# A change to a kernel

A Trainium2 kernel in raw Bass. Each change is traced through the code before it is run; then its result is given, and at the end why.

## The inputs

From the reference program:

~~~python
D_MODEL = 1024
BATCH = 1
SEQ = 256
DEPTH = 1
DEC_BATCH = 1
DEC_SEQ = 1024
PAST_LEN = 256
GRID_W = 64
NA_HEADS = 8
NA_HEAD_DIM = D_MODEL // 16
NA_WIDTH = NA_HEADS * NA_HEAD_DIM
NA_KH = 8
NA_KW = 16
POOL_WINDOWS = (2, 4, 8, 16)
POOL_GROUPS = 4
POOL_WIDTH = D_MODEL // 4
POOL_GROUP_DIM = POOL_WIDTH // POOL_GROUPS
CONV_WIDTH = D_MODEL // 4
CONV_K = 31
N_BRANCH = 3
N_IN = 3 * NA_WIDTH + POOL_WIDTH + 2 * CONV_WIDTH + N_BRANCH * D_MODEL
FFN_HIDDEN = ((8 * D_MODEL + 3 * 256 - 1) // (3 * 256)) * 256
N_MOD = 6
EPS = 1e-6
NEG_INF = -1e30
kernel_name = "hybrid_na_pool_conv_prefix_dit_step"
_drawn_inputs = setup_inputs
def setup_inputs(seed: int = 0) -> dict:
    key = jax.random.key(seed)
    ks = jax.random.split(key, 32)
    def nrm(k, shape, scale):
        return scale * jax.random.normal(k, shape, jnp.float32)
    D = D_MODEL
    kv_shape = (DEC_BATCH, DEPTH, PAST_LEN, NA_HEADS, NA_HEAD_DIM)
    return {
        "x_prompt": nrm(ks[0], (BATCH, SEQ, D), 1.0),
        "x_sample": nrm(ks[1], (DEC_BATCH, DEC_SEQ, D), 1.0),
        "cache_k": nrm(ks[2], kv_shape, 1.0),
        "cache_v": nrm(ks[3], kv_shape, 1.0),
        "c": nrm(ks[4], (DEC_BATCH, D), 1.0),
        "c_ctx": nrm(ks[5], (D,), 1.0),
        "w_mod": nrm(ks[6], (DEPTH, D, N_MOD * D), 0.5 * D ** -0.5),
        "b_mod": nrm(ks[7], (DEPTH, N_MOD * D), 0.02),
        "norm1_g": 1.0 + nrm(ks[8], (DEPTH, D), 0.05),
        "norm2_g": 1.0 + nrm(ks[9], (DEPTH, D), 0.05),
        "w_in": nrm(ks[10], (DEPTH, D, N_IN), D ** -0.5),
        "b_gate": nrm(ks[11], (DEPTH, N_BRANCH * D), 0.02),
        "rpb": nrm(ks[12], (DEPTH, NA_HEADS, 2 * NA_KH - 1, 2 * NA_KW - 1), 0.1),
        "w_oa": nrm(ks[13], (DEPTH, NA_WIDTH, D), NA_WIDTH ** -0.5),
        "w_pool": nrm(ks[14], (DEPTH, POOL_GROUPS, POOL_GROUP_DIM, POOL_GROUP_DIM), POOL_GROUP_DIM ** -0.5),
        "pool_scale": 1.0 + nrm(ks[15], (DEPTH, POOL_WIDTH), 0.05),
        "w_ob": nrm(ks[16], (DEPTH, POOL_WIDTH, D), POOL_WIDTH ** -0.5),
        "w_dw": nrm(ks[17], (DEPTH, CONV_K, CONV_WIDTH), CONV_K ** -0.5),
        "b_dw": nrm(ks[18], (DEPTH, CONV_WIDTH), 0.02),
        "conv_norm_g": 1.0 + nrm(ks[19], (DEPTH, CONV_WIDTH), 0.05),
        "conv_norm_b": nrm(ks[20], (DEPTH, CONV_WIDTH), 0.02),
        "w_oc": nrm(ks[21], (DEPTH, CONV_WIDTH, D), CONV_WIDTH ** -0.5),
        "w_out": nrm(ks[22], (DEPTH, D, D), D ** -0.5),
        "w_gu": nrm(ks[23], (DEPTH, D, 2 * FFN_HIDDEN), D ** -0.5),
        "w_down": nrm(ks[24], (DEPTH, FFN_HIDDEN, D), FFN_HIDDEN ** -0.5),
        "final_g": 1.0 + nrm(ks[25], (D,), 0.05),
    }
def setup_inputs(seed=0):
    import zlib
    import numpy as np
    out = dict(_drawn_inputs(seed))
    spreads = {}
    factors = {'cache_k': 6.071,
     'cache_v': 5.044,
     'norm2_g': 3.706,
     'b_gate': 8.0,
     'rpb': 64.0,
     'pool_scale': 7.856,
     'b_dw': 8.0,
     'conv_norm_g': 8.0,
     'conv_norm_b': 33.991}
    for name, (base, spread) in spreads.items():
        noise = np.random.default_rng([zlib.crc32(name.encode()), seed]).standard_normal(out[name].shape)
        drawn = base * np.exp(spread * noise) if base else spread * noise
        out[name] = __import__('jax').numpy.asarray(drawn.astype(out[name].dtype))
    for name, factor in factors.items():
        out[name] = (out[name] * factor).astype(out[name].dtype)
    return out
~~~

## The kernel

This version passes the check below. Parts that the changes do not touch are left out, as marked.

~~~python
import collections
from contextlib import ExitStack
import numpy as np
import concourse.bass as bass
from concourse import mybir
F32 = mybir.dt.float32
FR = mybir.dt.float32r
ACT = mybir.ActivationFunctionType
ALU = mybir.AluOpType
AX = mybir.AxisListType.X
P = 128
D = 1024
KD = D // P
LAT, CTX, PAST = 1024, 256, 256
T = LAT + CTX
NT = T // P
CHUNKS = ((0, 512), (512, LAT), (LAT, T))
HEADS, DH = 8, 64
NAW = HEADS * DH
KH, KW, GW = 8, 16, 64
ROWS = LAT // GW
# ... lines 22 to 24 left out
HID = 2816
BLOCKS = HID // (2 * P)
EPS = 1e-6
NEG = -1e30
N_IN = 3 * NAW + PW + 2 * CW + 3 * D
P_COL, A_COL, G_COL, GATE_COL = 3 * NAW, 3 * NAW + PW, 3 * NAW + PW + CW, 3 * NAW + PW + 2 * CW
OFF = {}
# ... lines 32 to 37 left out
CB = HALF + LAT + HALF + CTX + HALF
CV = LAT + HALF + CTX
CCTX = LAT + HALF
# ... lines 41 to 56 stand in the diff
    bm = g.cols[:, OFF["b_mod"] + a * KD:OFF["b_mod"] + b * KD]
    g.nc.vector.tensor_tensor(g.mod[:, a * KD:b * KD, :], source.rearrange("p (m j) -> p m j", j=2),
                              bm.rearrange("p (m j) -> p m j", j=1).broadcast_to([P, (b - a) * KD, 2]), ALU.add).then_inc(done, 1)
def mod_gain(g, n, gain, part, done):
    gv = g.cols[:, OFF[gain]:OFF[gain] + KD].rearrange("p (m j) -> p m j", j=1).broadcast_to([P, KD, 2])
    g.nc.vector.scalar_tensor_tensor(g.gain[:, n, :, :], g.mod[:, part * KD:(part + 1) * KD, :], 1.0, gv,
                                     ALU.add, ALU.mult).then_inc(done, 1)
class Pipe:
    def __init__(self, g, ctx):
        nc = g.nc
        sb = lambda name, shape, dt=F32: ctx.enter_context(nc.sbuf_tensor(name, shape, dt))
        sem = lambda name: ctx.enter_context(nc.semaphore(name))
        self.raw = sb("w_raw", [P, KD * P])
        self.hi = sb("w_hi", [P, 2, KD * P], FR)
        self.lo = sb("w_lo", [P, 2, KD * P], FR)
        self.raw_in, self.hi_ready, self.lo_ready = sem("w_raw_in"), sem("w_hi_ready"), sem("w_lo_ready")
PIECES = ((0, 0, 512, 0), (1, 0, 512, 512), (2, 0, CTX, LAT))
def padded(tok, lead, ctx_at):
    return lead + tok if tok < LAT else ctx_at
MIX_COLS = ([G_COL, A_COL, G_COL + P, A_COL + P, P_COL, P_COL + P]
            + [2 * NAW + i * P for i in range(4)] + [NAW + i * P for i in range(4)] + [i * P for i in range(4)])
MIX = len(MIX_COLS)
U_V, U_K, U_Q = 6, 10, 14
U_MEAN, U_VAR, U_POOL = 11, 12, 13
RING = 4
# ... lines 82 to 104 left out
    for part, (w, a) in enumerate(((wh, ah), (wh, al), (wl, ah))):
# ... lines 106 to 113 left out
def front_engines(g, W, held):
    nc = g.nc
    with ExitStack() as ctx:
        signals = []
        def sem(name):
            signals.append(held.enter_context(nc.semaphore(name)))
            return signals[-1]
        sb = lambda name, shape, dt=F32: ctx.enter_context(nc.sbuf_tensor(name, shape, dt))
# ... lines 122 to 126 left out
        late = sb("xT_then_mixers", [P, 2 * CV + 2 * PB + 2 * T + T + T])
        XT = late[:, 0:KD * T].rearrange("p (k t) -> p k t", k=KD)
        at = 0
# ... lines 130 to 133 left out
        conv, summed, evac = (v.rearrange("p (t n) -> p t n", t=2) for v in views[:3])
# ... lines 135 to 148 left out
        vt = sb("vt", [P, NT, P])
# ... lines 150 to 152 left out
        cached_kT = sb("cached_kT", [P, 4, PAST])
        wp = sb("wp", [P, 2, P])
        c_stack = nc.alloc_sbuf_tensor_at("silu_c_stack", [P, KD, P], FR, offset=aligned(nc.sbuf_base))
        mod_acc = sb("mod_acc", [P, 2, 2, 2 * P])
        normed = sb("normed0", [P, 3, CHUNKS[0][1]])
        tok = sb("tok_rstd0", [P, 2, NT])
# ... lines 159 to 165 left out
        ctx_turned, xt_ctx_ready, table_ready = sem("x_ctx_turned"), sem("xt_ctx_ready"), sem("sqrt_table_ready")
# ... lines 167 to 169 left out
        done, a_free, d_free = sem("mix_done"), sem("mix_free_act"), sem("mix_free_dve")
# ... lines 171 to 176 left out
        stored = (sem("evac_stored0"), sem("evac_stored1"))
        tok_stored, ck_stored, branch_stored = g.tok_stored, sem("ck_stored"), sem("mixer_branches_stored")
# ... lines 179 to 185 stand in the diff
        STEPS = 2 * KD
        modp = g.aux[:, 1, 0:2 * 3 * KD]
        banks = g.ps_all[:, 0:2, :]
        ctx_banks = (0, 1, 6, 7)
        RB = (g.ps_all[:, 2, :], g.ps_all[:, 3, :], g.ps_all[:, 5, 0:CTX])
        RB_TILES = ((0, 4), (4, 8), (8, 10))
        rows = g.ps_all[:, 4:8, :].rearrange("p b n -> p (b n)")
# ... lines 193 to 198 left out
        def after(n):
            return (d_free if by_vector(JOBS[n]) else a_free), freed(n)
# ... lines 201 to 203 left out
        def w_slot(u):
            if u == 2:
# ... lines 206 to 212 stand in the diff
            def load_w(u):
                if u:
                    sp.wait_ge(W.lo_ready, u)
                col = MIX_COLS[u] if u < MIX else GATE_COL + (u - MIX) * D
                sp.dma_start(W.raw[:, :].rearrange("p (k n) -> p k n", n=P), wv[:, :, col:col + P]).then_inc(W.raw_in, 48)
# ... lines 218 to 228 left out
            def load_inv(t):
                for half in range(2):
                    sp.dma_start(invs[t][half * 64:(half + 1) * 64, :],
                                 g.d["inv_count"][2 * t + half:2 * t + half + 1, :].broadcast_to([64, T])).then_inc(inv_in, 16)
            def store_rows(u):
                b = u % 2
                sp.wait_ge(a_free, copied(u))
                dst = g.d["qT"][u - U_Q, :, :] if u >= U_Q else g.d["kT"][u - U_K, :, 0:T]
                sp.dma_start(dst, evac[:, b, :]).then_inc(stored[b], 16)
            def store_tokens(u):
                sp.wait_ge(tok_ready, turns(u + 1))
                if u >= U_K:
                    col = (u - U_K) * P
# ... lines 242 to 251 stand in the diff
                if b <= LAT // P:
                    sp.dma_start(x_rows[:, a:b, :], g.d["x_sample"][a * P:b * P, :].rearrange("(t p) n -> p t n", p=P)).then_inc(x_in[n], 16)
# ... lines 254 to 516 left out
        def scalar(act):
            def split(u):
# ... lines 519 to 523 left out
                nc.scalar.activation(w_slot(u)[0], W.raw[:, :], ACT.Copy).then_inc(W.hi_ready, 1)
            def evacuate(u, c):
                n = JOB["unit", u, c]
                a, b = CHUNKS[c]
                ps = g.ps_all[:, n % RING, :]
                act.wait_ge(done, n + 1)
                if u in (0, 2):
                    if u == 2:
                        act.wait_ge(d_free, c + 1)
                    nc.scalar.activation(sig[:, a:b], ps[:, 0:b - a], ACT.Sigmoid).then_inc(a_free, 1)
                elif u in (4, 5):
                    for _, c0, w, tok in [p for p in PIECES if p[0] == c]:
                        at = padded(tok, 8, PCTX)
                        last = nc.scalar.activation(ppad[:, u - 4, at:at + w], ps[:, c0:c0 + w], ACT.Copy)
                    last.then_inc(a_free, 1)
                else:
                    if c == 0:
                        if u >= U_K + 2:
# ... lines 542 to 548 stand in the diff
                    if 0 not in parts:
                        return
                    act.wait_ge(turned, at + 1)
                    act.wait_ge(tok_stored, stored_tokens(u))
                    nc.scalar.activation(kt_ctx[:, :, :], flip[:, at % 2, 0:256].rearrange("p (t n) -> p t n", t=2), ACT.Copy).then_inc(tok_ready, 1)
                    return
                for part in parts:
                    a, b = V_PARTS[part]
                    act.wait_ge(turned, at + part + 1)
                    if part == 0 and u > U_V:
                        act.wait_ge(tok_stored, stored_tokens(u))
                    nc.scalar.activation(vt[:, a:b, :], flip[:, (at + part) % 2, 0:(b - a) * P].rearrange("p (t n) -> p t n", n=P), ACT.Copy).then_inc(tok_ready, 1)
            def cached_k_out():
                act.wait_ge(ck_turned, 1)
                for h in range(2):
                    nc.scalar.activation(cached_kT[:, 2 * h:2 * h + 2, :], flip[:, h, :].rearrange("p (a t) -> p a t", a=2), ACT.Copy).then_inc(ck_out, 1)
            def upper(n):
# ... lines 566 to 569 left out
                else:
# ... lines 571 to 574 left out
                    for p, q, j in token_pieces(a, b):
                        last = nc.scalar.activation(normed[:, n % 3, p - a:q - a], xn[:, f, p:q], ACT.Identity,
                                                    bias=g.mod[:, f, j:j + 1], scale=g.gain[:, 0, f, j:j + 1])
                    last.then_inc(act_scaled, 1)
                    act.wait_ge(act_scaled, n // 2 + 1)
                nc.scalar.activation(g.AH[:, f, a:b], normed[:, n % 3, 0:b - a], ACT.Copy).then_inc(ah_ready, 1)
# ... lines 581 to 587 left out
            def square_tile(t):
                src = x_rows[:, t, :] if t < LAT // P else x_ctx[:, t - LAT // P, :]
                if t:
                    act.wait_ge(sq_done, t)
                nc.scalar.activation(normed[:, :, :].rearrange("p b n -> p (b n)")[:, 0:D], src, ACT.Square,
                                     accum_out=tok[:, 0, t:t + 1]).then_inc(sq_done, 1)
# ... lines 594 to 650 left out
            for u in range(MIX):
# ... lines 652 to 676 left out
                if u == U_POOL:
                    for t in range(2):
                        for c in range(3):
# ... lines 680 to 682 left out
                            nc.scalar.activation(ppad[:, t, a:b], g.ps_all[:, n % RING, 0:b - a], ACT.Copy,
                                                 scale=g.cols[:, OFF["pool_scale"] + t:OFF["pool_scale"] + t + 1]).then_inc(a_free, 1)
                    split(u + 2)
                if u == 15:
                    for t in range(2):
                        act.wait_ge(ln_step, 1 + 2 * (t + 1))
                        for n, at in ((LAT, 0), (CTX, CCTX)):
                            x = conv[:, t, at:at + n]
                            nc.scalar.activation(x, x, ACT.Silu, bias=g.cols[:, OFF["cn_b"] + t:OFF["cn_b"] + t + 1],
                                                 scale=g.cols[:, OFF["cn_g"] + t:OFF["cn_g"] + t + 1]).then_inc(silu_ready, 1)
            act.wait_ge(mod_used, NG)
            nc.scalar.activation(g.mod[:, 2 * KD:5 * KD, :], modp.rearrange("p (m j) -> p m j", j=2), ACT.Copy).then_inc(mod_out, 1)
        def vector(dve):
# ... lines 696 to 834 left out
            both = mod_cols.rearrange("p (m s j) -> p m s j", s=2, j=2)
# ... lines 836 to 901 left out
            pool.wait_ge(sq_ready, 2)
            nc.gpsimd.tensor_tensor(sig[:, :], sig[:, :], square, ALU.add).then_inc(sq_summed, 1)
# ... lines 904 to 923 stand in the diff
BESIDE = 21
TURN, TIMES = 2, 3
STEPS = HEADS * QT
STEPS_END = STEPS + TIMES
# ... lines 928 to 936 left out
class Gates:
    def __init__(self, g, ctx, W):
        sem = lambda name: ctx.enter_context(g.nc.semaphore(name))
# ... lines 940 to 942 left out
        self.rows = g.nc.dram_tensor("gates", (GATES, P, T), F32, kind="Internal").ap()
def attention_engines(g, G, sem, front):
# ... lines 945 to 947 left out
    with ExitStack() as ctx:
# ... lines 949 to 972 stand in the diff
        scored, max_step, max_ready, past_ready, local_ready, sum_step, sum_ready, normal = (
            sem("scored"), sem("max_step"), sem("max_ready"), sem("past_exp_ready"), sem("local_exp_ready"), sem("sum_step"), sem("sum_ready"), sem("normalised"))
        t_done, p_hi, p_lo = (sem("t_done0"), sem("t_done1")), (sem("p_hi0"), sem("p_hi1")), (sem("p_lo0"), sem("p_lo1"))
        times_v, summed_v, olo_ready, out_ready, out_stored = (sem("times_v"), sem("summed_v"), sem("olo_ready"),
                                                               sem("out_ready"), sem("out_stored"))
# ... lines 978 to 993 stand in the diff
        wv = g.d["w_in"].rearrange("(k p) n -> p k n", p=P)
        def sync(sp):
            def load_w(u):
                sp.wait_ge(W.lo_ready, MIX + u)
                col = GATE_COL + (u % 3) * D + (u // 3) * P
                sp.dma_start(W.raw[:, :].rearrange("p (k n) -> p k n", n=P), wv[:, :, col:col + P]).then_inc(W.raw_in, 48)
            def load_k(h):
                if h:
                    sp.wait_ge(v_lo, h)
                for half in range(2):
                    sp.dma_start(kq_src[half * 64:half * 64 + 64, :], k_rows[h * 64:h * 64 + 64, :]).then_inc(k_in, 16)
            def load_q(h):
                sp.wait_ge(k_lo, h + 1)
# ... lines 1007 to 1025 stand in the diff
                u, c = q // 3, q % 3
# ... lines 1027 to 1039 stand in the diff
            load_b(0, 0)
            store_gate(1)
            load_q(0)
            store_gate(2)
            load_b(0, 1)
            store_gate(3)
            load_v(0)
            for s in range(STEPS_END + 1):
# ... lines 1048 to 1051 left out
                    load_w(3)
                h, n = s // QT, s % QT
# ... lines 1054 to 1074 stand in the diff
            def gate_piece(x):
                q, k = x // KD, x % KD
# ... lines 1077 to 1089 left out
            def scores(s):
                b, n = s // QT % 2, s % QT
                if n == 0:
# ... lines 1093 to 1107 stand in the diff
                for m, K in enumerate((KA, KB)):
                    mm = nc.tensor.matmul(psS_past, q, K[:, b, k0:k0 + PAST], start=(m == 0), stop=(m == 1))
                mm.then_inc(scored, 1)
            def turn(s):
                pe.wait_ge(normal, s + 1)
                for bank, bl in enumerate(blocks(s % QT)):
                    if bl:
                        pe.wait_ge(p_lo[bank], b0(s) if bank == 0 else s)
                        for j, _ in bl:
                            mm = nc.tensor.transpose(psT[:, turned_at(j):turned_at(j) + P], prob[:, s % 3, j * P:(j + 1) * P], g.ident[:, :])
                        mm.then_inc(t_done[bank], 1)
            def value(s):
                b, n = s // QT % 2, s % QT
                if n == 0:
                    pe.wait_ge(v_lo, s // QT + 1)
                if n < NL:
                    pe.wait_ge(p_lo[0], b0(s) + 1)
                pe.wait_ge(p_lo[1], s + 1)
                if s >= 2:
                    pe.wait_ge(summed_v, s - 1)
                both = sum(blocks(n), [])
                for m, (j, v) in enumerate(both):
                    mm = nc.tensor.matmul(psV[s % 2][:, 0:2 * P], VV[:, b, v, :], PT[:, s % 2, j, :], start=(m == 0), stop=(m == len(both) - 1))
# ... lines 1131 to 1133 left out
            for s in range(STEPS_END):
# ... lines 1135 to 1143 left out
                if 0 <= s - TIMES < STEPS:
                    value(s - TIMES)
        def scalar(act):
            def split(u):
# ... lines 1148 to 1150 left out
                nc.scalar.activation(W.hi[:, u % 2, :], W.raw[:, :], ACT.Copy).then_inc(W.hi_ready, 1)
            def prepare(what, h):
                b = h % 2
                if what == "k":
                    act.wait_ge(k_in, h * 32 + 32)
# ... lines 1156 to 1165 stand in the diff
                n = CHUNKS[c][1] - CHUNKS[c][0]
                act.wait_ge(g_done, q + 1)
                if q >= 2:
                    act.wait_ge(g_stored[q % 2], 16 * (q // 2))
                col = OFF["b_gate"] + (u % 3) * KD + u // 3
                nc.scalar.activation(staged[:, q % 2, 0:n], psG[:, q % 2, 0:n], ACT.Identity, bias=g.cols[:, col:col + 1]).then_inc(g_free, 1)
            def exponential(s):
                plan = tile_plan(s % QT)
                act.wait_ge(max_ready, s + 1)
                c = st[:, s % 4, :]
# ... lines 1176 to 1182 stand in the diff
                for bank, bl in enumerate(blocks(s % QT)):
                    if bl:
# ... lines 1185 to 1196 stand in the diff
                gate_out(q)
            prepare("k", 0)
# ... lines 1199 to 1201 left out
            nc.scalar.activation(st[:, 3, 3:4], g.eps[:, 0:1], ACT.Exp).then_inc(table_loaded, 1)
            for s in range(STEPS_END + 1):
                h, n = s // QT, s % QT
# ... lines 1205 to 1218 left out
                if h + 1 < HEADS:
                    if n == (2 if h else 3):
                        prepare("k", h + 1)
                    elif n == 5:
# ... lines 1223 to 1242 stand in the diff
                dve.wait_ge(scored, s + 1)
                if s >= 3:
                    dve.wait_ge(t_done[1], s - 2)
                c = st[:, s % 4, :]
# ... lines 1247 to 1257 stand in the diff
            def total(s):
                c = st[:, s % 4, :]
                if not tile_plan(s % QT):
                    dve.wait_ge(past_ready, s + 1)
                else:
                    dve.wait_ge(local_ready, b0(s) + 1)
                    nc.vector.tensor_tensor(c[:, 4:5], c[:, 3:4], c[:, 4:5], ALU.add).then_inc(sum_step, 1)
                    dve.wait_ge(sum_step, b0(s) + 1)
                nc.vector.reciprocal(c[:, 5:6], c[:, 4:5]).then_inc(sum_ready, 1)
            def lower(s):
                for bank, bl in enumerate(blocks(s % QT)):
                    if bl:
                        dve.wait_ge(p_hi[bank], (b0(s) if bank == 0 else s) + 1)
                        j0, j1 = bl[0][0], bl[-1][0] + 1
                        nc.vector.tensor_tensor(PT[:, s % 2, j0:j1, P:2 * P], psT[:, turned_at(j0):turned_at(j0) + (j1 - j0) * P].rearrange("p (j n) -> p j n", n=P),
                                                PT[:, s % 2, j0:j1, 0:P].bitcast(F32), ALU.subtract).then_inc(p_lo[bank], 1)
# ... lines 1274 to 1293 stand in the diff
                h, n = s // QT, s % QT
                if s < STEPS:
# ... lines 1296 to 1298 left out
                if 0 <= s - TIMES - 1 < STEPS:
                    gather(s - TIMES - 1)
                if 0 <= s - TURN < STEPS:
# ... lines 1302 to 1312 stand in the diff
                nc.gpsimd.tensor_tensor(W.lo[:, u % 2, :], W.raw[:, :], W.hi[:, u % 2, :].bitcast(F32), ALU.subtract).then_inc(W.lo_ready, 1)
            def prepare(what, h):
                b = h % 2
                if what == "k":
                    pool.wait_ge(k_hi, h + 1)
                    nc.gpsimd.tensor_tensor(KB[:, b, :], kq_src[:, :], KA[:, b, :].bitcast(F32), ALU.subtract).then_inc(k_lo, 1)
# ... lines 1319 to 1345 stand in the diff
                    normalise(s - 1)
                if s == 1:
                    prepare("v", 0)
                if s == QT:
                    clear(g, front.signals)
# ... lines 1351 to 1376 stand in the diff
UNITS_WO = GATES + KD
UNITS_FFN = UNITS_WO + KD
HTILES = HID // P
PROJ = (("w_oc", 0, (6, 7), 2), ("w_ob", 2, (4, 5), 1), ("w_oa", 4, (0, 1, 2, 3), 0))
# ... lines 1381 to 1384 left out
FFN_AT = {unit: UNITS_FFN + n for n, unit in enumerate(FFN)}
# ... lines 1386 to 1399 left out
REAR_AT = {job: n for n, job in enumerate(REAR)}
# ... lines 1401 to 1445 left out
READ = {"P2": 0, "P6": 4, "P5": 8, "P3": 12}
# ... lines 1447 to 1455 left out
def rear_counts():
    seen, counts = collections.Counter(), []
# ... lines 1458 to 1478 left out
def rear_engines(g, G, sem, attention):
    nc = g.nc
    W, g_stored = G.W, G.stored
    with ExitStack() as ctx:
        R0 = g.operands_end + 4 * (KD * P) * 5
        at = lambda name, shape, offset, dt=F32: nc.alloc_sbuf_tensor_at(name, shape, dt, offset=R0 + offset)
        ROW = 4 * KD * T
        BH = at("BH", [P, KD, T], 0, FR)
        BL = at("BL", [P, KD, T], ROW, FR)
        rows = at("branch_and_gates", [P, 3, 3 * WIDE], 2 * ROW)
# ... lines 1489 to 1529 left out
        done, a_free, d_free, s_free = sem("rear_done"), sem("rear_free_act"), sem("rear_free_dve"), sem("rear_free_stat")
        rb_free = sem("rear_free_rstd")
        b_in, b_hi, b_lo = [sem(f"branch_in{b}") for b in range(3)], sem("branch_hi"), sem("branch_lo")
# ... lines 1533 to 2496 left out
        def vector(dve):
# ... lines 2498 to 2744 left out
            def last_scale(t):
                dve.wait_ge(last_step, 2)
                dve.wait_ge(y_gained, 4)
                for half in range(2):
                    part = y_out[t % 5][:, half * 512:(half + 1) * 512]
# ... lines 2750 to 2887 left out
def phase_middle(g):
    nc = g.nc
    g.operands_end = nc.sbuf_base
    with ExitStack() as ctx:
# ... lines 2892 to 2898 stand in the diff
            attention = attention_engines(g, G, sem, front)
        rear = rear_engines(g, G, sem, attention)
# ... lines 2901 to 2930 left out
def build(nc, arrays, phases=9, scratch_kind="Internal"):
# ... lines 2932 to 2938 left out
    with ExitStack() as ctx:
        sb = lambda name, shape, dt=F32: ctx.enter_context(nc.sbuf_tensor(name, shape, dt))
# ... lines 2941 to 2949 left out
        g.ps_all = ctx.enter_context(nc.psum_tensor("ps_all", [P, 8, 512], F32))
        g.ps = g.ps_all[:, 0:6, :].rearrange("p (s c) n -> p s c n", s=2)
# ... lines 2952 to 2957 left out
def lay_out(i):
    both = np.stack([columns(i["c"][0]), columns(i["c_ctx"])], axis=2).reshape(P, 2 * KD)
# ... lines 2960 to 2962 left out
    rpb = np.zeros((HEADS, 2 * KH - 1, 2 * GW - 1), np.float32)
# ... lines 2964 to 2967 left out
    row = np.arange(P)[:, None] // GW
    seen = (np.arange(WIN)[None] >= row) & (np.arange(WIN)[None] < row + KH)
    inv = []
    for w in (2, 4, 8, 16):
        row = []
# ... lines 2973 to 2976 left out
    a = {
        "cols": np.ascontiguousarray(np.concatenate(packed, axis=1)),
        "ident": np.eye(P, dtype=np.float32),
        "col_mask": np.tile(np.where(inside, 0.0, NEG), (2, 1)).astype(np.float32),
# ... lines 2981 to 2999 left out
~~~

## The check

Each version is built for the chip and then run in the instruction-level simulator with its race detector on. The run must end, and the outputs must be finite and agree with the reference within bounds. A version can fail by a data race, a semaphore race, a deadlock, NaN or inf, wrong values, a read of memory that it has not written, or a refusal by the build. The simulator fills memory that was never written with NaN and refuses most reads of bytes that still belong to an earlier tile.

## Change 1, to the kernel above

~~~diff
--- before.py
+++ after.py
@@ -41,16 +41,11 @@
 PB = 8 + LAT + 16 + CTX + 8
 PCTX = 8 + LAT + 16
 WIN = 10
-TROWS, TCOLS = 8, 16
-WROWS, WCOLS = 12, 32
-COL0 = (0, 8, 24, 32)
-KIND = (0, 1, 1, 2)
-KINDS = 3
-SPAN = WCOLS + TCOLS
-WINDOWS = len(COL0) * ROWS * WCOLS // P
-V_CTX, V_PAST = WINDOWS, WINDOWS + CTX // P
+TCOLS = 8
+STRIPES = GW // TCOLS
+REACH = 3 * TCOLS
+V_CTX, V_PAST = STRIPES, STRIPES + CTX // P
 V_BLOCKS = V_PAST + PAST // P
-V_STORES = 16 * (2 * len(COL0) + 2)
 class Ctx:
     pass
 def mod_bias(g, a, b, source, done):
@@ -179,7 +174,6 @@
         mod_in = (sem("late_wmod_in0"), sem("late_wmod_in1"))
         acc_step, mod_used, mod_out, mod_step = sem("mod_acc_step"), sem("mod_acc_used"), sem("late_mod_out"), sem("late_mod_step")
         wv = g.d["w_in"].rearrange("(k p) n -> p k n", p=P)
-        v_windows = g.v_windows.rearrange("(w t e c) n -> w e c t n", w=len(COL0), t=LAT // P, e=2)
         wmv = g.d["w_mod"].rearrange("(k p) n -> p k n", p=P)
         NG = 3 * D // (2 * P)
         MOD0 = 2 * D
@@ -206,7 +200,7 @@
                 return w2_hi[:, :], w2_lo[:, :]
             return W.hi[:, u % 2, :], W.lo[:, u % 2, :]
         def stored_tokens(u):
-            return V_STORES * min(u - U_V, U_K - U_V) + 32 * max(u - U_K, 0)
+            return 32 * (u - U_V)
         def turns(u):
             return 0 if u < U_V else 3 * (u - U_V) if u <= U_K else 12 + min(u - U_K, 4)
         def sync(sp):
@@ -242,10 +236,7 @@
                     sp.dma_start(g.d["new_k"][:, col:col + P].rearrange("(t p) n -> p t n", p=P), kt_ctx[:, :, :]).then_inc(tok_stored, 32)
                     return
                 col = (u - U_V) * P
-                for n, kc in enumerate(COL0):
-                    for parity in range(2):
-                        sp.dma_start(v_windows[n, parity, :, :, col:col + P], vt[parity * GW + kc:parity * GW + kc + WCOLS, 0:LAT // P, :]).then_inc(tok_stored, 16)
-                sp.dma_start(g.d["v"][LAT:T, col:col + P].rearrange("(t p) n -> p t n", p=P), vt[:, 8:10, :]).then_inc(tok_stored, 16)
+                sp.dma_start(g.d["v"][:, col:col + P].rearrange("(t p) n -> p t n", p=P), vt[:, :, :]).then_inc(tok_stored, 16)
                 sp.dma_start(g.d["new_v"][:, col:col + P].rearrange("(t p) n -> p t n", p=P), vt[:, 8:10, :]).then_inc(tok_stored, 16)
             def load_rows(n):
                 a, b = X_GROUPS[n]
@@ -542,7 +533,11 @@
                             act.wait_ge(stored[u % 2], 16 * ((u - U_K) // 2))
                         if U_V + 2 <= u < U_Q + 2:
                             act.wait_ge(turned, turns(u - 1))
-                    nc.scalar.activation(evac[:, u % 2, a:b], ps[:, 0:b - a], ACT.Copy).then_inc(a_free, 1)
+                    if c < 2:
+                        out = evac[:, u % 2, 0:LAT].rearrange("p (s r c) -> p s r c", s=STRIPES, c=TCOLS)[:, :, a // GW:b // GW, :]
+                        nc.scalar.activation(out, ps.rearrange("p (r s c) -> p s r c", s=STRIPES, c=TCOLS), ACT.Copy).then_inc(a_free, 1)
+                    else:
+                        nc.scalar.activation(evac[:, u % 2, a:b], ps[:, 0:b - a], ACT.Copy).then_inc(a_free, 1)
             def token_major(u, parts):
                 at = turns(u)
                 if u >= U_K:
@@ -904,20 +899,21 @@
         return Engines(sync, tensor, scalar, vector, gpsimd, ((mod_step, 2), (branch_stored, 16 * 6)), after, signals)
 V_PARTS = ((0, 4), (4, 8), (8, 10))
 QT = NT
-LOCAL = WROWS * WCOLS
+LOCAL = ROWS * REACH
 PCOLS = LOCAL + PAST
-HALVES = ((0, LAT // 2), (LAT // 2, T))
-HALF_TILES = (4, QT)
+PARTS = ((0, LAT // 2), (LAT // 2, LAT), (LAT, T))
+PART_TILES = (STRIPES, STRIPES, QT)
 def tile_plan(n):
-    return divmod(n, len(COL0)) if n < LAT // P else None
+    return [s for s in (n - 1, n, n + 1) if 0 <= s < STRIPES] if n < STRIPES else None
+def local_at(n):
+    return LOCAL - P * len(tile_plan(n))
 def window_start(row):
     return min(max(row - KH // 2, 0), ROWS - KH)
 def blocks(n):
     plan = tile_plan(n)
     if plan is None:
         return [], [(3, V_CTX), (4, V_CTX + 1)]
-    half, group = plan
-    return [(j, len(COL0) * group + half + j) for j in range(3)], [(3, V_PAST), (4, V_PAST + 1)]
+    return [(3 - len(plan) + j, s) for j, s in enumerate(plan)], [(3, V_PAST), (4, V_PAST + 1)]
 def turned_at(j):
     return j * P if j < 3 else 512 + (j - 3) * P
 GATES = 3 * KD
@@ -949,24 +945,24 @@
         sb = lambda name, shape, dt=F32: ctx.enter_context(nc.sbuf_tensor(name, shape, dt))
         KW_ = T + PAST
         kq_src = sb("kq_src", [P, KW_])
-        bias_src = sb("bias_src", [P, 2, WROWS, SPAN])
+        bias_src = sb("bias_src", [P, ROWS, REACH])
         QS = sb("QS", [P, 2, T], FR)
         KA = sb("KA", [P, 2, KW_], FR)
         KB = sb("KB", [P, 2, KW_], FR)
         VV = sb("VV", [P, 2, V_BLOCKS, 2 * DH], FR)
-        bias = sb("bias", [P, 2, KINDS, LOCAL])
-        col_mask = sb("col_mask", [P, KINDS, WCOLS])
+        bias = sb("bias", [P, 2, 2, LOCAL])
+        col_mask = sb("col_mask", [P, 2, REACH])
         prob = sb("prob", [P, 3, PCOLS])
         PT = sb("PT", [P, 2, 5, 2 * P], FR)
-        OT = sb("OT", [P, T])
-        OLO = sb("OLO", [64, HALVES[1][1] - HALVES[1][0]])
+        OT = sb("OT", [P, 2, T])
+        OLO = sb("OLO", [64, LAT // 2])
         st = sb("softmax_cols", [P, 4, 6])
         psG = g.ps_all[:, 0:2, :]
         psS_local, psS_past = g.ps_all[:, 3, 0:LOCAL], g.ps_all[:, 4, 0:PAST]
         psT = g.ps_all[:, 5:7, :].rearrange("p b n -> p (b n)")
         psV = (g.ps_all[:, 2, :], g.ps_all[:, 7, :])
         q_in, k_in, v_in, mask_in = sem("q_in"), sem("k_in"), sem("v_in"), sem("mask_in")
-        b_in, b_cleared = (sem("b_in0"), sem("b_in1")), sem("b_cleared")
+        b_in, b_cleared = sem("b_in"), sem("b_cleared")
         v_src = kq_src[:, 0:V_BLOCKS * DH].rearrange("p (t n) -> p t n", n=DH)
         q_hi, q_lo, k_hi, k_lo, v_hi, v_lo = sem("q_hi"), sem("q_lo"), sem("k_hi"), sem("k_lo"), sem("v_hi"), sem("v_lo")
         table_ready, table_loaded = sem("bias_ready"), sem("exp_table_loaded")
@@ -978,16 +974,12 @@
         NL = LAT // P
         def b0(s):
             return (s // QT) * NL + min(s % QT, NL)
-        def tables_ready(h, half):
-            return table_ready, KINDS * (2 * h + half + 1)
+        def tables_ready(h):
+            return table_ready, 2 * (h + 1)
         def chunks_ending(s):
             return [q for q in range(3 * BESIDE) if chunk_step(q) == s]
         def units_freed(s):
             return [q // 3 for q in chunks_ending(s) if q % 3 == 2]
-        def by_tiles(tiles, tokens):
-            return [(tiles[:, n * 2 * P:(n + 1) * 2 * P].rearrange("p (r c) -> p r c", c=TCOLS),
-                     tokens[:, 0:LAT].rearrange("p (r c) -> p r c", c=GW)[:, :, n * TCOLS:(n + 1) * TCOLS]) for n in range(len(COL0))] + [
-                        (tiles[:, LAT:T], tokens[:, LAT:T])]
         q_rows = g.d["qT"].rearrange("a p t -> (a p) t")
         k_rows = g.d["kT"].rearrange("a p t -> (a p) t")
         out_rows = g.d["branch"].rearrange("a p t -> (a p) t")
@@ -1007,19 +999,18 @@
                 for half in range(2):
                     sp.dma_start(kq_src[half * 64:half * 64 + 64, 0:T], q_rows[h * 64:h * 64 + 64, :]).then_inc(q_in, 16)
             def load_b(h, half):
-                if h:
-                    sp.wait_ge(*tables_ready(h - 1, half))
-                else:
-                    sp.wait_ge(b_cleared, half + 1)
-                for r in range(TROWS):
-                    row = TROWS * half + r
+                if half == 0:
+                    if h:
+                        sp.wait_ge(*tables_ready(h - 1))
+                    else:
+                        sp.wait_ge(b_cleared, 1)
+                for row in range(half * ROWS // 2, (half + 1) * ROWS // 2):
                     first = window_start(row)
-                    at = first - half * KH // 2
-                    sp.dma_start(bias_src[r * TCOLS:(r + 1) * TCOLS, half, at:at + KH, :], rpb_rows(g, h, first - row + KH - 1)).then_inc(b_in[half], 16)
+                    sp.dma_start(bias_src[row * TCOLS:(row + 1) * TCOLS, first:first + KH, :], rpb_rows(g, h, first - row + KH - 1)).then_inc(b_in, 16)
             def load_v(h):
                 sp.wait_ge(q_lo, h + 1)
                 col = slice(h * DH, (h + 1) * DH)
-                for at, src in ((0, g.v_windows), (V_CTX, g.d["v"][LAT:T, :]), (V_PAST, g.d["cache_v"])):
+                for at, src in ((0, g.d["v"]), (V_PAST, g.d["cache_v"])):
                     part = src[:, col].rearrange("(t p) n -> p t n", p=P)
                     sp.dma_start(v_src[:, at:at + part.shape[1], :], part).then_inc(v_in, 16)
             def store_gate(q):
@@ -1027,13 +1018,12 @@
                 a, b = CHUNKS[c]
                 sp.wait_ge(g_free, q + 1)
                 sp.dma_start(G.rows[u, :, a:b], staged[:, q % 2, 0:b - a]).then_inc(g_stored[q % 2], 16)
-            def store_out(h, half):
-                sp.wait_ge(out_ready, 2 * h + half + 1)
-                a, b = HALVES[half]
-                sp.dma_start(out_rows[h * 64:h * 64 + 64, a:b], OT[0:64, a:b]).then_inc(out_stored, 16)
+            def store_out(h, part):
+                sp.wait_ge(out_ready, 3 * h + part + 1)
+                a, b = PARTS[part]
+                sp.dma_start(out_rows[h * 64:h * 64 + 64, a:b], OT[0:64, h % 2, a:b]).then_inc(out_stored, 16)
             sp.wait_ge(*front.ends[0])
-            for group, kind in ((0, 0), (1, 1), (3, 2)):
-                sp.dma_start(col_mask[:, kind, :], mask_rows(g, group)).then_inc(mask_in, 16)
+            sp.dma_start(col_mask[:, 0, :], mask_rows(g)).then_inc(mask_in, 16)
             load_k(0)
             load_w(2)
             store_gate(0)
@@ -1054,21 +1044,20 @@
                 if h + 1 < HEADS:
                     if s == 1 or (n == 0 and h):
                         load_k(h + 1)
-                    if n in (1, 4):
-                        load_b(h + 1, n // 4)
+                    if n in (1, 2):
+                        load_b(h + 1, n - 1)
                     elif n == 3:
                         load_q(h + 1)
                     elif n == 6:
                         load_v(h + 1)
-                if n == 9 and h < HEADS:
-                    store_out(h, 0)
-                if n == TIMES + 1 and h > 0:
-                    store_out(h - 1, 1)
+                if h > 0 and n in (3, 4, 5):
+                    store_out(h - 1, n - 3)
                 for u in units_freed(s - 3):
                     if 0 < u <= BESIDE - 2:
                         load_w(u + 3)
-            store_out(HEADS - 1, 1)
-            sp.wait_ge(out_stored, 16 * 2 * HEADS)
+            for part in (1, 2):
+                store_out(HEADS - 1, part)
+            sp.wait_ge(out_stored, 16 * len(PARTS) * HEADS)
             for b in range(2):
                 sp.wait_ge(g_stored[b], 16 * ((3 * BESIDE + 1 - b) // 2))
         def tensor(pe):
@@ -1093,15 +1082,12 @@
                     pe.wait_ge(q_lo, s // QT + 1)
                     pe.wait_ge(k_lo, s // QT + 1)
                 plan = tile_plan(n)
-                at = 2 * plan[1] + plan[0] if plan else n
-                q = QS[:, b, at * P:(at + 1) * P]
+                q = QS[:, b, n * P:(n + 1) * P]
                 if plan:
-                    r0, c0 = plan[0] * KH // 2, COL0[plan[1]]
                     if s:
                         pe.wait_ge(max_step, 2 * b0(s))
                     for m, K in enumerate((KA, KB)):
-                        keys = K[:, b, 0:LAT].rearrange("p (r c) -> p r c", c=GW)[:, r0:r0 + WROWS, c0:c0 + WCOLS]
-                        nc.tensor.matmul(psS_local.rearrange("p (i j) -> p i j", j=WCOLS), q, keys, start=(m == 0), stop=(m == 1))
+                        nc.tensor.matmul(psS_local[:, local_at(n):LOCAL], q, K[:, b, plan[0] * P:(plan[-1] + 1) * P], start=(m == 0), stop=(m == 1))
                 k0 = T if plan else LAT
                 if s:
                     pe.wait_ge(past_ready, s)
@@ -1156,10 +1142,9 @@
                     nc.scalar.activation(KA[:, b, :], kq_src[:, :], ACT.Copy).then_inc(k_hi, 1)
                 elif what == "q":
                     act.wait_ge(q_in, h * 32 + 32)
-                    for out, src in by_tiles(QS[:, b, :], kq_src):
-                        nc.scalar.activation(out, src, ACT.Copy, scale=DH ** -0.5).then_inc(q_hi, 1)
+                    nc.scalar.activation(QS[:, b, :], kq_src[:, 0:T], ACT.Copy, scale=DH ** -0.5).then_inc(q_hi, 1)
                 elif what == "v":
-                    act.wait_ge(v_in, h * 48 + 48)
+                    act.wait_ge(v_in, h * 32 + 32)
                     nc.scalar.activation(VV[:, b, :, 0:DH], v_src, ACT.Copy).then_inc(v_hi, 1)
             def gate_out(q):
                 u, c = q // 3, q % 3
@@ -1176,7 +1161,8 @@
                 pr = prob[:, s % 3, :]
                 nc.scalar.activation(pr[:, LOCAL:PCOLS], psS_past, ACT.Exp, bias=c[:, 2:3], accum_out=c[:, 4:5]).then_inc(past_ready, 1)
                 if plan:
-                    nc.scalar.activation(pr[:, 0:LOCAL], pr[:, 0:LOCAL], ACT.Exp, bias=c[:, 2:3], accum_out=c[:, 3:4]).then_inc(local_ready, 1)
+                    a = local_at(s % QT)
+                    nc.scalar.activation(pr[:, a:LOCAL], pr[:, a:LOCAL], ACT.Exp, bias=c[:, 2:3], accum_out=c[:, 3:4]).then_inc(local_ready, 1)
             def upper(s):
                 if s >= 2:
                     act.wait_ge(times_v, s - 1)
@@ -1185,12 +1171,12 @@
                         act.wait_ge(t_done[bank], (b0(s) if bank == 0 else s) + 1)
                         j0, j1 = bl[0][0], bl[-1][0] + 1
                         nc.scalar.activation(PT[:, s % 2, j0:j1, 0:P], psT[:, turned_at(j0):turned_at(j0) + (j1 - j0) * P].rearrange("p (j n) -> p j n", n=P), ACT.Copy).then_inc(p_hi[bank], 1)
-            def lower_rows(h, half):
-                act.wait_ge(summed_v, h * QT + HALF_TILES[half])
-                if 2 * h + half:
-                    act.wait_ge(out_ready, 2 * h + half)
-                a, b = HALVES[half]
-                nc.scalar.activation(OLO[:, 0:b - a], OT[64:P, a:b], ACT.Copy).then_inc(olo_ready, 1)
+            def lower_rows(h, part):
+                act.wait_ge(summed_v, h * QT + PART_TILES[part])
+                if 3 * h + part:
+                    act.wait_ge(out_ready, 3 * h + part)
+                a, b = PARTS[part]
+                nc.scalar.activation(OLO[:, 0:b - a], OT[64:P, h % 2, a:b], ACT.Copy).then_inc(olo_ready, 1)
             split(1)
             act.wait_ge(*front.ends[1])
             for q in range(2):
@@ -1223,20 +1209,16 @@
                         prepare("q", h + 1)
                     elif n == 8:
                         prepare("v", h + 1)
-                if n == 9 and h < HEADS:
-                    lower_rows(h, 0)
-                if n == TIMES + 1 and h > 0:
-                    lower_rows(h - 1, 1)
-            lower_rows(HEADS - 1, 1)
+                if h > 0 and n in (2, 3, 4):
+                    lower_rows(h - 1, n - 2)
+            lower_rows(HEADS - 1, 2)
         def vector(dve):
             def prepare(h):
                 b = h % 2
                 r = 64 if b == 0 else 0
-                parts = by_tiles(QS[r:r + 64, b, :], kq_src[r:r + 64, :])
-                for n, (part, src) in enumerate(parts):
-                    dve.wait_ge(q_hi, h * len(parts) + n + 1)
-                    op = nc.vector.scalar_tensor_tensor(part, src, DH ** -0.5, part.bitcast(F32), ALU.mult, ALU.subtract)
-                op.then_inc(q_lo, 1)
+                part = QS[r:r + 64, b, :]
+                dve.wait_ge(q_hi, h + 1)
+                nc.vector.scalar_tensor_tensor(part, kq_src[r:r + 64, 0:T], DH ** -0.5, part.bitcast(F32), ALU.mult, ALU.subtract).then_inc(q_lo, 1)
             def maximum(s):
                 b, n = s // QT % 2, s % QT
                 plan = tile_plan(n)
@@ -1247,11 +1229,12 @@
                 if not plan:
                     nc.vector.tensor_reduce(c[:, 2:3], psS_past, AX, ALU.max, negate=True).then_inc(max_ready, 1)
                     return
-                half, group = plan
-                if group == 0:
-                    dve.wait_ge(*tables_ready(s // QT, half))
+                h, a = s // QT, local_at(n)
+                if n == 0:
+                    dve.wait_ge(*tables_ready(h))
+                seen = bias[:, b, 1, P:LOCAL] if n == 0 else bias[:, b, 1, 0:2 * P] if n == STRIPES - 1 else bias[:, b, 0, :]
                 nc.vector.tensor_reduce(c[:, 1:2], psS_past, AX, ALU.max).then_inc(max_step, 1)
-                nc.vector.tensor_tensor_reduce(prob[:, s % 3, 0:LOCAL], psS_local, bias[:, half, KIND[group], :],
+                nc.vector.tensor_tensor_reduce(prob[:, s % 3, a:LOCAL], psS_local[:, a:LOCAL], seen,
                                                1.0, -3.0e38, ALU.add, ALU.max, c[:, 0:1]).then_inc(max_step, 1)
                 dve.wait_ge(max_step, 2 * (b0(s) + 1))
                 nc.vector.tensor_scalar(c[:, 2:3], c[:, 0:1], c[:, 1:2], -1.0, ALU.max, ALU.mult).then_inc(max_ready, 1)
@@ -1274,20 +1257,18 @@
             def gather(s):
                 h, n = s // QT, s % QT
                 dve.wait_ge(times_v, s + 1)
-                if h and n in (0, HALF_TILES[0]):
-                    dve.wait_ge(out_stored, 16 * (2 * (h - 1) + (n > 0) + 1))
-                plan = tile_plan(n)
-                if plan:
-                    half, group = plan
-                    out = OT[:, half * LAT // 2:(half + 1) * LAT // 2].rearrange("p (r w c) -> p w r c", r=TROWS, c=TCOLS)[:, group, :, :]
+                if h > 1 and n == 0:
+                    dve.wait_ge(out_stored, 16 * len(PARTS) * (h - 1))
+                if tile_plan(n):
+                    out = OT[:, h % 2, 0:LAT].rearrange("p (r w c) -> p w r c", r=ROWS, c=TCOLS)[:, n, :, :]
                     both = psV[s % 2][:, 0:2 * P].rearrange("p (a r c) -> p r c a", a=2, c=TCOLS)
                 else:
-                    out, both = OT[:, n * P:(n + 1) * P], psV[s % 2][:, 0:2 * P].rearrange("p (a q) -> p q a", a=2)
+                    out, both = OT[:, h % 2, n * P:(n + 1) * P], psV[s % 2][:, 0:2 * P].rearrange("p (a q) -> p q a", a=2)
                 nc.vector.tensor_reduce(out, both, AX, ALU.add).then_inc(summed_v, 1)
-            def add_rows(h, half):
-                a, b = HALVES[half]
-                rows = OT[0:64, a:b]
-                dve.wait_ge(olo_ready, 2 * h + half + 1)
+            def add_rows(h, part):
+                a, b = PARTS[part]
+                rows = OT[0:64, h % 2, a:b]
+                dve.wait_ge(olo_ready, 3 * h + part + 1)
                 nc.vector.tensor_tensor(rows, rows, OLO[:, 0:b - a], ALU.add).then_inc(out_ready, 1)
             prepare(0)
             for s in range(STEPS_END + 1):
@@ -1302,11 +1283,9 @@
                     lower(s - TURN)
                 if n == 5 and h + 1 < HEADS:
                     prepare(h + 1)
-                if n == 9 and h < HEADS:
-                    add_rows(h, 0)
-                if n == TIMES + 1 and h > 0:
-                    add_rows(h - 1, 1)
-            add_rows(HEADS - 1, 1)
+                if h > 0 and n in (2, 3, 4):
+                    add_rows(h - 1, n - 2)
+            add_rows(HEADS - 1, 2)
         def gpsimd(pool):
             def lower(u):
                 pool.wait_ge(W.hi_ready, MIX + u + 1)
@@ -1319,27 +1298,28 @@
                 elif what == "v":
                     pool.wait_ge(v_hi, h + 1)
                     nc.gpsimd.tensor_tensor(VV[:, b, :, DH:2 * DH], v_src, VV[:, b, :, 0:DH].bitcast(F32), ALU.subtract).then_inc(v_lo, 1)
-            def tables(h, half):
-                pool.wait_ge(b_in[half], 16 * TROWS * (h + 1))
-                if h:
-                    pool.wait_ge(max_step, 2 * (b0((h - 1) * QT + 4 * half + 3) + 1))
-                for kind in range(KINDS):
-                    seen = bias_src[:, half, :, TCOLS // 2 * kind:TCOLS // 2 * kind + WCOLS]
-                    nc.gpsimd.tensor_tensor(bias[:, half, kind, :].rearrange("p (i j) -> p i j", j=WCOLS), seen[:, :, ::-1],
-                                            col_mask[:, kind, :].rearrange("p (a j) -> p a j", a=1).broadcast_to([P, WROWS, WCOLS]), ALU.add).then_inc(table_ready, 1)
+            def tables(h):
+                b = h % 2
+                pool.wait_ge(b_in, 16 * ROWS * (h + 1))
+                if h >= 2:
+                    pool.wait_ge(max_step, 2 * (h - 1) * NL)
+                seen = bias_src[:, :, ::-1].rearrange("p r (s c) -> p s r c", c=TCOLS)
+                for kind in range(2):
+                    mask = col_mask[:, kind, :].rearrange("p (s a c) -> p s a c", a=1, c=TCOLS).broadcast_to([P, 3, ROWS, TCOLS])
+                    nc.gpsimd.tensor_tensor(bias[:, b, kind, :].rearrange("p (s r c) -> p s r c", r=ROWS, c=TCOLS), seen, mask, ALU.add).then_inc(table_ready, 1)
             def normalise(s):
-                a = 0 if tile_plan(s % QT) else LOCAL
+                a = local_at(s % QT) if tile_plan(s % QT) else LOCAL
                 pool.wait_ge(sum_ready, s + 1)
                 c, pr = st[:, s % 4, :], prob[:, s % 3, :]
                 nc.gpsimd.tensor_scalar(pr[:, a:PCOLS], pr[:, a:PCOLS], c[:, 5:6], 1.0, ALU.mult, ALU.mult).then_inc(normal, 1)
             lower(1)
-            pool.wait_ge(mask_in, 16 * KINDS)
-            for half in range(2):
-                nc.gpsimd.memset(bias_src[:, half, :, :], NEG).then_inc(b_cleared, 1)
+            pool.wait_ge(mask_in, 16)
+            nc.gpsimd.memset(bias_src[:, :, :], NEG).then_inc(b_cleared, 1)
+            nc.gpsimd.memset(col_mask[:, 1, :], 0.0).then_inc(b_cleared, 1)
             prepare("k", 0)
-            tables(0, 0)
             lower(2)
-            tables(0, 1)
+            pool.wait_ge(b_cleared, 2)
+            tables(0)
             for s in range(STEPS_END):
                 h, n = s // QT, s % QT
                 if 0 <= s - 1 < STEPS:
@@ -1351,26 +1331,24 @@
                 for u in units_freed(s - 1):
                     if 0 < u <= BESIDE - 2:
                         lower(u + 2)
-                if n == 1 and 0 < h < HEADS:
-                    tables(h, 1)
                 if h + 1 < HEADS:
                     if n == (2 if h else 3):
                         prepare("k", h + 1)
-                    elif n == 4:
-                        tables(h + 1, 0)
+                    elif n == 6:
+                        tables(h + 1)
                     elif n == 8:
                         prepare("v", h + 1)
         return Engines(sync, tensor, scalar, vector, gpsimd,
                        [(g_free, 3 * BESIDE), (g_free, 3 * BESIDE - 1), (summed_v, STEPS)] + [(max_step, 2 * HEADS * NL), (past_ready, STEPS)]
                        + [(p_lo[0], HEADS * NL), (p_lo[1], STEPS), (summed_v, STEPS)])
-def mask_rows(g, group):
+def mask_rows(g):
     mask = g.d["col_mask"]
-    return bass.AP(tensor=mask.tensor, offset=mask.offset + group * TCOLS * GW + COL0[group], ap=[[0, TROWS], [GW, TCOLS], [1, WCOLS]])
+    return bass.AP(tensor=mask.tensor, offset=mask.offset + TCOLS * GW, ap=[[0, ROWS], [GW, TCOLS], [1, REACH]])
 def rpb_rows(g, h, first):
     rpb = g.d["rpb"]
     rows, width = 2 * KH - 1, 2 * GW - 1
-    return bass.AP(tensor=rpb.tensor, offset=rpb.offset + (h * rows + first) * width + WCOLS,
-                   ap=[[1, TCOLS], [width, KH], [1, SPAN]])
+    return bass.AP(tensor=rpb.tensor, offset=rpb.offset + (h * rows + first) * width + GW - KW,
+                   ap=[[1, TCOLS], [width, KH], [1, REACH]])
 RCH = ((0, 512), (512, LAT), (LAT, T))
 FIRST_PASS, SECOND_PASS = (0, 2), (1,)
 WIDE = 512
@@ -2892,7 +2870,6 @@
         sem = lambda name: ctx.enter_context(nc.semaphore(name))
         W = Pipe(g, ctx)
         g.tok_stored = sem("tok_stored")
-        g.v_windows = nc.dram_tensor("v_windows", (WINDOWS * P, NAW), F32, kind="Internal").ap()
         with ExitStack() as held:
             front = front_engines(g, W, held)
             G = Gates(g, ctx, W)
~~~

### Trace

1. The diff, in order.
 - Constants: tiles become 8-column stripes, `STRIPES`=8, `REACH`=24, `V_CTX`=8, `V_PAST`=10, `V_BLOCKS`=12.
 - Front sync: `v_windows` goes; V is stored by one DMA into `g.d["v"]` plus one into `new_v`; `stored_tokens` becomes 32 per unit.
 - Front scalar: chunks 0 and 1 go into `evac` in stripe order.
 - Attention layout: `LOCAL`=16*24=384, `PARTS` has three pieces, `tile_plan` lists stripes, `local_at` and `blocks` change.
 - Buffers: `bias_src` [P,16,24], `bias` double-buffered by head with two kinds, `OT` double-buffered by head, `OLO` 512 wide; `b_in` is one semaphore.
 - Sync: `load_b`, `load_v`, `store_out` at n 3,4,5.
 - Tensor, scalar, vector: contiguous Q and K operands, partial local ranges, `lower_rows`/`add_rows` at n 2,3,4; the `out_stored` wait in `gather` changes.
 - Pool: one `tables(h)`; mask kind 1 is a memset. `mask_rows` and `rpb_rows` get new offsets.

2. Does the stripe evacuation have matching shapes? `ps` is 512 wide, "(r s c)" gives r=8, s=8, c=8. `out` takes rows `a // GW:b // GW`, 0:8 for chunk 0 and 8:16 for chunk 1, so [P,8,8,8] on both sides. The write is F32 to SBUF and ScalarE may read PSUM. Each stripe block now depends on both chunks. The transposes' waits stand in left-out lines, so nothing is claimed of them. The context chunk stays plain.

3. Token store counts. Unit 6: two DMAs, 32. Units 7 to 9 bring 128 at u=10, and 32*(10-6)=128. K units add 32 each. `act.wait_ge(tok_stored, stored_tokens(u))` precedes the rewrite of `vt`, and the next stores need the later `tok_ready`. These waits are exact.

4. Do three stripes cover the neighbourhood? Query columns 8n..8n+7 have starts 8n-8..8n-1 inside, so keys end at 8n+14 at most; stripes n-1..n+1 cover that. n=0 has start 0 and keys 0..15, stripes 0 and 1. n=7 has start 48 and keys 48..63, stripes 6 and 7. Zero mask is right at both edges. Slices `P:LOCAL` and `0:2 * P` are both 256 wide, matching `a`=128.

5. Bias index. New: offset 48, partition column i, reversed position 23-j, so 71+i-j. With d = key-query = j-i-8 this is 63-d. Old kind 1 gave 32+i+8+31-j, the same value. Largest index 48+7+23=78, under 127. Mask rows begin at query column 8, keys 0..23, which is stripe 1's interior pattern. Row placement writes `first:first + KH` over a `NEG` memset covering all 16 rows.

6. New operands. `tables` has [P,3,16,8] for output, reversed source and broadcast mask: three free dimensions, all SBUF, on Pool. The Trainium skill's VectorE operand page names three 3-D patterns for a tensor-tensor instruction, with partitions counted apart on its SBUF page. The matmul is 384 or 256 columns in bank 3, under 512.

7. Unwritten reads at the edges? For n=0, `blocks` gives j=1,2, and `prob` from 128 is written by the reduce, exponentiated, normalised from `local_at` and transposed at j=1,2. `PT` j=1..4 is written and multiplied. j=0 is never read. `VV` blocks 0..9 come from `v`, 10..11 from `cache_v`: two DMAs, `v_in` 32 per head. This closes.

8. Table recycling. `load_b(h+1,0)` waits `table_ready` 2(h+1), so `tables(h)` has read `bias_src`. `b_in` reaches 256 per head, and the next head's loads start only after that table is built. `tables(h)` for h=2 waits `max_step` 16, all of head 0's local tiles; bias[0] is then free. `b_cleared` 1 covers the memset of `bias_src`, and 2 covers the mask.

9. Can the prologue lock? `tables(0)` now needs `load_b(0, 1)`, behind `store_gate(2)` and `load_q(0)`. `load_q(0)` needs `k_lo` 1, from `prepare("k", 0)` before `tables(0)`. The gate for q=2 lies partly in left-out scalar lines, so no cycle can be shown.

10. Output rows, head 1. DVE at s=22 runs gather(18), then add_rows(1,0); scalar's `lower_rows` needs `summed_v` 18, met. At s=23 gather(19), then add_rows(1,1). At s=24 gather(20), then add_rows(1,2), whose scalar wait is `summed_v` 20, met. `OLO` reuse is held by `out_ready` 3h+part. Last trip s=83: n=3 runs part 1 of head 7, then part 2 after the loop; sync stores part 0 at s=83 and parts 1, 2 after. The final count is 16*3*8=384.

11. Space. `VV` loses 2*8*128*4=8192 bytes, `bias` and `bias_src` shrink, `OT` grows by 5120. The total falls.

12. Is the `out_stored` wait exact? gather(20), h=2, n=0, runs at s=24 with `dve.wait_ge(out_stored, 16 * len(PARTS) * (h - 1))` = 48. It is meant to say that head 0's three stores have read `OT[:, 0]`. Before it in DVE order, add_rows(1,0) and add_rows(1,1) have raised `out_ready` to 4 and 5. Sync's `store_out(1, 0)` waits only for 4 and `store_out(1, 1)` for 5. Both can be issued before DVE's wait and add up to 32 to the same `out_stored`.

13. Does anything order head 0's stores before those? Sync does not wait on `out_stored` until after the loop. DVE's first such wait is this one, since `h > 1`. All sit on one queue, but the Trainium skill's DMA page says completion is not FIFO per issuing engine, and that a wait on a semaphore shared by two DMAs in flight can be filled by the later one. So 48 can be met by store(0,0), store(0,1) and store(1,0), with store(0,2) open, or by partial counts while store(0,0) still reads. The increments meeting the wait are ambiguous.

14. Was that so before? There gather(h,0) waited 16*(2h-1), through store(h-1,0), and the second half's add_rows came after that gather, so no further store could have been issued. gather(h,4) waited 32h, with store(h,0) only after n=9. Both were exact. `g_stored` and `stored` are split by parity, which keeps theirs exact. The new wait leaves two later stores unordered with it, and recurs for h=3..7.

15. Weighing. Geometry, bias, masks, counts and edge blocks close. The finding is the shared `out_stored`: waits at h=2 onward can be met by head h-1's increments. It rests on dependency, not speed; in ordinary timing the old stores finish long before, so values would likely be right. Forecast: the detector reports a semaphore race at gather(20), with the overwritten `OT` as its data side. The residual doubt is whether the detector treats stores of one queue as ordered.

Verdict before the run: it fails with a semaphore race (chance of passing: 30 in 100).

### Result

The version passed the check. It also gave the right result on a Trainium2 chip.

## Why change 1 passed

A near version failed with a data race:

~~~text
RaceCondition: Single-core race (core 0)
WRITE(bias_src) without proper synchronization with prior op READ(xT_then_mixers) that updates mixer_branches_stored to 96, but this WRITE only waited on mixer_branches_stored >= 32. The prior op is SDMA packets on HWDGE queue of SP (qSPDynamicHW) engines 0,1,2,3,4,5,6,7,8,9,10,11,12,13,14,15 (#83 on engine 0).
Prior Instruction I-284 :  SP DMACopy wait:S[ln_silu]>=4 out=[dt.float32@branch_dram_set+1147904:[[1280, 128], [1, 256]]] in=[dt.float32@xT_then_mixers_set+2334:[[10334, 128], [1, 256]]] queue=qSPDynamicHW mode=Copy oob_is_err=True cce_op=AluOpType.bypass single_packet=False ant_dge_precooked=True  update:S[mixer_branches_stored]+=16
[cut]
~~~

From that version to this one:

~~~diff
--- before.py
+++ after.py
@@ -1314,9 +1314,9 @@
                 nc.gpsimd.tensor_scalar(pr[:, a:PCOLS], pr[:, a:PCOLS], c[:, 5:6], 1.0, ALU.mult, ALU.mult).then_inc(normal, 1)
             lower(1)
+            pool.wait_ge(mask_in, 16)
             nc.gpsimd.memset(bias_src[:, :, :], NEG).then_inc(b_cleared, 1)
             nc.gpsimd.memset(col_mask[:, 1, :], 0.0).then_inc(b_cleared, 1)
             prepare("k", 0)
             lower(2)
-            pool.wait_ge(mask_in, 16)
             pool.wait_ge(b_cleared, 2)
             tables(0)
~~~

The riskiest place is Pool's first write over front memory in attention, the `memset` of `bias_src`. The near version's message names a WRITE of `bias_src`, which the moved line shows to be that `memset`, racing DMA I-284, which reads `xT_then_mixers` and brings `mixer_branches_stored` to 96. Pool had inherited only >= 32.

The rule comes from the message: a compute write over reused bytes needs the completion of an old DMA reader, issued by another engine, in the writer's own wait chain. `lower(1)` cannot supply it, because scalar runs `split(1)` before `act.wait_ge(*front.ends[1])`, the wait for 96.

Here `pool.wait_ge(mask_in, 16)` stands before the memset. Sync issues the mask DMA only after `sp.wait_ge(*front.ends[0])`, behind the front's own sync program, so the mask DMA follows I-284 on the same queue. Both divide over 16 engines, and by the Trainium skill's DMA page each engine's increment lands after that engine's earlier writes, so `mask_in` at 16 also means that the branch stores have finished. Whether a front wait that is not printed orders them too cannot be seen. The near version has the same wait after the memset, where it protects only the mask's reader. The kernel before the change also waited, with `16 * KINDS`, before its memsets.

The `out_stored` waits hold as well. `value(20)` needs `v_lo` 3, hence `load_v(2)`, issued at s=16 after head 0's last store at s=15. By the Trainium skill's DMA page, each engine's semaphore increment lands after its earlier writes, and both transfers divide over 16 engines. Head 0's stores are therefore finished before `gather(20)` writes.

The trace in hindsight. Step 13 went wrong. It asked what orders head 0's stores, looked only at waits on `out_stored`, and concluded that store(0,2) could still be open. The line above that wait, `dve.wait_ge(times_v, s + 1)`, was not followed. It leads to `pe.wait_ge(v_lo, s // QT + 1)`, then `v_in`, then a DMA issued on sync after those stores. The DMA page's strongly ordered increment finishes the argument, though step 13 cited that page only for its warning. Later heads have the same order: head 5's stores fall at s=63 to 65, `load_v(7)` at s=66, and `gather(70)` follows. Step 15's fault is therefore absent, and its "can be met by head h-1's increments" has no consequence, because the older increments have already landed.

No step visited `mask_in` or the first write over front memory. For these memsets step 8 looked only at `b_cleared`, which orders what follows them, and step 11 counted bytes without asking whose they had been. Comparing `front.ends[0]`, `front.ends[1]` and Pool's prologue showed which wait mattered.

To carry over. When a prologue is reordered in a phase that reuses an earlier phase's SBUF, check that each engine's first write into the reused bytes follows a wait carrying the old DMA readers' completion. Before calling a shared DMA semaphore ambiguous, follow the other waits of the same instruction to any later DMA on the same queue and those engines.
